# A change to a kernel

A Trainium2 kernel in raw Bass. Each change is traced through the code before it is run; then its result is given, and at the end why.

## The inputs

From the reference program:

~~~python
D_MODEL = 2048
BATCH = 1
SEQ = 256
DEPTH = 2
CHUNK = 64
Q_BLOCK = 128
HA = 8
A_NOPE = 128
A_ROPE = 64
A_V = 128
Q_RANK = 384
KV_RANK = 128
ROPE_THETA = 10000.0
HB = 4
B_DH = 64
HC = 4
C_DH = 128
LEFT_CHUNKS = 8
REL_CLIP = 256
REL_SIZE = REL_CLIP + CHUNK
MIX_WIDTH = HA * A_V + HB * 2 * B_DH + HC * C_DH
IN_SIZES = (Q_RANK, KV_RANK, A_ROPE,
            HB * 2 * B_DH, HB * 2 * B_DH, HB * 2 * B_DH,
            HC * C_DH, HC * C_DH, HC * C_DH)
IN_WIDTH = sum(IN_SIZES)
D_FF = 4 * D_MODEL
EPS = 1e-6
NEG = -1e30
DEPTH_2 = 1
N_META = 16
HEAD_DIM = 64
ATTN_WIDTH = D_MODEL // 2
N_HEADS = ATTN_WIDTH // HEAD_DIM
N_KV_HEADS = N_HEADS // 4
KV_GROUP = N_HEADS // N_KV_HEADS
KV_WIDTH = N_KV_HEADS * HEAD_DIM
SSM_WIDTH = D_MODEL - ATTN_WIDTH
SSM_GROUP_CH = 16
SSM_GROUPS = SSM_WIDTH // SSM_GROUP_CH
SSM_STATE = 64
WINDOW = 128
BLOCK = 128
PAD = BLOCK - N_META
D_FF_2 = 4 * D_MODEL
IN_WIDTH_2 = ATTN_WIDTH + 2 * KV_WIDTH + SSM_WIDTH
NORM_EPS = 1e-6
def setup_inputs(seed=0):
    out = dict(first_inputs(seed))
    for name, value in second_inputs(seed + 1).items():
        if name != "x":
            out[name + "_2"] = value
    return out
def setup_inputs(seed=0):
    import zlib
    import numpy as np
    out = dict(_drawn_inputs(seed))
    spreads = {}
    factors = {'attn_norm': 3.108,
     'q_a_norm': 8.0,
     'kv_a_norm': 8.0,
     'lambda_q2': 5.735,
     'diff_subln': 4.989,
     'rel_bias': 6.687,
     'ssm_lambda_re_2': 200.0,
     'ssm_lambda_im_2': 38.464,
     'ssm_log_step_2': 41.728,
     'ssm_b_re_2': 52.624,
     'ssm_b_im_2': 53.128,
     'ssm_c_re_2': 54.672,
     'ssm_c_im_2': 53.616}
    for name, (base, spread) in spreads.items():
        noise = np.random.default_rng([zlib.crc32(name.encode()), seed]).standard_normal(out[name].shape)
        drawn = base * np.exp(spread * noise) if base else spread * noise
        out[name] = __import__('jax').numpy.asarray(drawn.astype(out[name].dtype))
    for name, factor in factors.items():
        out[name] = (out[name] * factor).astype(out[name].dtype)
    return out
~~~

## The kernel

This version passes the check below. Parts that the changes do not touch are left out, as marked.

~~~python
from contextlib import ExitStack
import numpy as np
import concourse.bass as bass
from concourse import mybir
F32 = mybir.dt.float32
F32R = mybir.dt.float32r
ALU = mybir.AluOpType
ACT = mybir.ActivationFunctionType
AX_X = mybir.AxisListType.X
RADD = bass.bass_isa.ReduceOp.add
P = 128
D = 2048
KT = D // P
S = 256
META = 16
# ... lines 16 to 49 left out
C_IN = 15
C_MLA = 3
C_O = 8
C_UP = 8
FCH = 4
C_FFN = FCH * 2 * C_UP
C_LAYER = C_IN + C_MLA + C_O + C_FFN
R_LAYER = C_LAYER - C_MLA
C_IN2, C_GLU, C_O2 = 10, 2, 8
C_ALL = DEPTH * C_LAYER + C_IN2 + C_GLU + C_O2 + C_FFN
CW = 256
CE = KT * CW
W = 512
NC = D // W
# ... lines 64 to 90 left out
def build(nc, stream, params, tables, tables2, cbias, xrow, gfin, metaT, smat, out, stabs, urow, yrow):
# ... lines 92 to 100 left out
    raw = [place(f"raw{i}", [P, KT, CW]) for i in range(2)]
    hi = [place(f"w_hi{i}", [P, KT, P], F32R) for i in range(2)]
# ... lines 103 to 106 left out
    xg_hi, xg_lo = xg[:, 0], xg[:, 1]
# ... lines 108 to 114 left out
    ones = place("ones", [P, P])
# ... lines 116 to 132 left out
    def par_at(name, i=0, n=1):
        return par[:, bass.ds(COLS[name] + i, n)]
# ... lines 135 to 137 left out
    ident = table("ident")
# ... lines 139 to 259 left out
    with ExitStack() as ctx:
        bank = [ctx.enter_context(nc.psum_tensor(f"bank{i}", [P, 512], F32)) for i in range(8)]
        def sem(name):
            return ctx.enter_context(nc.semaphore(name))
        par_landed = sem("par_landed")
        ident_landed = sem("ident_landed")
# ... lines 266 to 272 stand in the diff
        evac_done = sem("evac_done")
        low_out = sem("low_out")
        folded = sem("folded")
        const_ready = sem("const_ready")
        lam_chain = sem("lam_chain")
        lam_sum = sem("lam_sum")
        lam_exp = sem("lam_exp")
        xhi_ready = sem("xhi_ready")
        xlo_ready = sem("xlo_ready")
        sq_ready = sem("sq_ready")
        xt_done = sem("xt_done")
# ... lines 284 to 410 left out
        TILES_LAYER = 2 * R_LAYER
# ... lines 412 to 417 left out
        C2_LAYER = C_LAYER // 2
# ... lines 419 to 429 left out
        SSM_HALVES = {5: (0,), 6: (1,), 7: (2,), 8: (3,), 9: (4,), 10: (5,), 11: (6, 7), 12: (8,), 13: (9,), 14: (10, 11),
                      15: (12,), 16: (13,), 17: (14, 15)}
        SSM_SPLITS = {7: 0, 9: 1, 11: 2, 12: 3, 14: 4, 15: 5, 17: 6, 18: 7}
        SSM_ADDED = {9: 0, 12: 1, 15: 2, 18: 3}
        SSM_SUMS = 6
# ... lines 435 to 440 stand in the diff
        END = -1
        def gated_tiles(t):
            return [4 * (t // 2) + 2 * e + t % 2 for e in range(2)]
        def evacuated(T):
            return T + 6
        def pair_free(T, c):
            return evacuated(T - 3) if c == 0 else evacuated(T - 5)
        def bank_free(T, t):
            return evacuated(T - t - (5 if t < 2 else 1))
        def multiplied(T):
            return T + 3
        def lo_count(T, half):
            return 2 * T + half + 9
        def chunk_landed(c2):
# ... lines 455 to 472 stand in the diff
                    for i in range(2):
                        load_behind(l * R_LAYER + 2 * q + i, l * C_LAYER + 2 * q + i + 2, i)
                load_behind(l * R_LAYER + C_IN - 1, l * C_LAYER + C_IN + 1, 0)
                sp.wait_ge(uq_done, 14 * l + RAW0_FREE)
                load(l * C_LAYER + 18, 0)
                sp.wait_ge(uq_done, 14 * l + RAW0_FREE + 1)
                sp.dma_start(unread[:], stream[l * C_LAYER + 17][:, CE - 32:]).then_inc(landed[1], 16)
                sp.wait_ge(uq_done, 14 * l + RAW1_FREE)
                load(l * C_LAYER + 19, 1)
                c0, R0 = l * C_LAYER + 20, l * R_LAYER + C_IN
                def pair(n, between=None):
                    load_behind(R0 + n, c0 + n, 0)
                    if between is not None:
                        between()
                    load_behind(R0 + n + 1, c0 + n + 1, 1)
                def load_matrices(i):
                    sp.dma_start(sbc[:], smat[i]).then_inc(smat_landed, 16)
                def first_matrices():
                    sp.wait_ge(olo_ready, OTHERS * l + OTHERS)
                    sp.wait_ge(onlo_ready, HB * l + HB)
                    load_matrices(4 * l)
                def store_tables(i):
                    sp.wait_ge(tabs_out, i + 1)
                    sp.dma_start(stabs[i][:, 0:TAB_F], tabs[:]).then_inc(tabs_stored, 16)
                    sp.dma_start(stabs[i][:, TAB_F:TAB_ALL].rearrange("p (e j n) -> p e j n", e=2, j=PT),
# ... lines 498 to 501 left out
                with sp.Fori(0, 5) as q:
                    pair(6 + 2 * q)
                with sp.Fori(0, FCH - 1) as f:
                    def tables_and_matrices():
                        store_tables(4 * l + f)
                        load_matrices(4 * l + f + 1)
                    pair(16 + 16 * f, tables_and_matrices)
                    with sp.Fori(0, 7) as q:
                        pair(18 + 16 * f + 2 * q)
# ... lines 511 to 516 stand in the diff
            def load_drive(i):
                sp.dma_start(drv[i % 2][:].rearrange("p e j n -> p (e j n)"), stabs[i][:, TAB_E:TAB_TRIG]).then_inc(drv_landed[i % 2], 16)
            def load_trig(i):
# ... lines 520 to 526 stand in the diff
            load_drive(0)
            load_trig(0)
            load_drive(1)
            load_trig(1)
            chunk(2)
            load_readout(0)
            sp.wait_ge(u_landed[0], 16)
            load_trig(2)
            load_readout(1)
            sp.wait_ge(u_landed[1], 16)
            for s in range(1, 12):
                if 0 <= s - 2 and s < T2:
                    sp.wait_ge(bu_done, s - 1)
                    load_drive(s)
                if s % 2 == 1 and s < 10:
                    chunk((s + 1) // 2 + 2)
                if 0 <= s - 3 and s < T2:
                    sp.wait_ge(state_ready, s - 2)
                    load_trig(s)
                if 0 <= s - 4 and s - 2 < T2:
                    sp.wait_ge(y_done, s - 3)
                    load_readout(s - 2)
            with sp.Fori(0, (C_ALL - B2 - 8) // 2) as q:
                for i in range(2):
                    load_behind(R2 + 6 + 2 * q + i, B2 + 8 + 2 * q + i, i)
            T_LAST = T_FFN2 + 2 * T_UP * FCH - T_UP
            for c in range(NC):
                for m in range(2):
                    sp.wait_ge(evac_done, evacuated(T_LAST + 4 * c + 2 * m + 1))
                    sp.dma_start(out[:, m, W * c:W * c + W], x[:, m, W * c:W * c + W]).then_inc(stored, 16)
            sp.wait_ge(stored, 32 * NC)
        @block.tensor
        def _(pe):
            pe.sem_inc(tile_done, 2)
            def mm(o, a, b, start, stop):
                return pe.matmul(o, a, b, start=start, stop=stop, skip_group_check=True)
            def row_with_meta(b, j, k):
                mm(bank[b][:, 0:L2], hi[j][:, k, :], xg[:, 0, k, :], k == 0, False)
                mm(bank[b][:, 0:L2], hi[j][:, k, :], xg[:, 1, k, :], False, False)
                return mm(bank[b][:, 0:L2], lo[j][:, k, :], xg[:, 0, k, :], False, k == KT - 1)
            def paired_row(b, j, k):
                o = bank[b][:, 0:2 * S].rearrange("p (e n) -> p e n", e=2)
                mm(o, hi[j][:, k, :], xg[:, :, k, META:], k == 0, False)
                return mm(bank[b][:, 0:S], lo[j][:, k, :], xg[:, 0, k, META:], False, k == KT - 1)
            def tile(T, b, j, before=None, free=None, row=paired_row, counts=1):
                pe.wait_ge(evac_done, evacuated(T - 4) if free is None else free)
                for h in range(2):
                    pe.wait_ge(lo_ready, lo_count(T, h))
                    for k in range(8 * h, 8 * h + 8):
                        if before is not None:
                            before(k)
                        last = row(b, j, k)
                last.then_inc(tile_done, counts)
            wide_hi, wide_lo = ([v[j][:].rearrange("p k n -> p (k n)").rearrange("p (k n) -> p k n", n=W) for j in range(2)]
                                for v in (hi, lo))
            def last_wide(T, c, k0):
                for m in range(2):
                    for i in range(4):
                        if m == 0 and i % 2 == 0:
                            pe.wait_ge(lo_ready, lo_count(T, i // 2))
                        k = (k0 + 12 + i) % KT
# ... lines 588 to 593 left out
            def wide(T, c, t, k0, before=None):
                if t == 0:
                    pe.wait_ge(evac_done, pair_free(T, c))
                for i in range(4):
                    if i % 2 == 0:
                        pe.wait_ge(lo_ready, lo_count(T, i // 2))
                    k = (k0 + 4 * t + i) % KT
# ... lines 601 to 609 left out
            def wide_values(T, t, free):
                def row(i, m):
                    k = 4 * t + i
                    x_hi, x_lo = (xg[:, e, k, META + P * m:META + P * m + P] for e in range(2))
                    mm(bank[m][:], x_hi, wide_hi[t % 2][:, i, :], k == 0, False)
                    mm(bank[m][:], x_hi, wide_lo[t % 2][:, i, :], False, False)
                    return mm(bank[m][:], x_lo, wide_hi[t % 2][:, i, :], False, k == KT - 1)
                pe.wait_ge(lo_ready, lo_count(T, 0))
                for m in range(2):
                    if t == 0:
                        pe.wait_ge(evac_done, free[m])
                    for i in range(2):
                        row(i, m)
                pe.wait_ge(lo_ready, lo_count(T, 1))
# ... lines 624 to 627 left out
            def out_half(T, t, h, b, k0):
                pe.wait_ge(lo_ready, lo_count(T, h))
                for i in (2 * h, 2 * h + 1):
                    k = k0 + 4 * t + i
                    for m in range(2):
                        o = bank[b + m][:]
                        a_hi, a_lo = (v[:, k, P * m:P * m + P] for v in (act_hi, act_lo))
                        mm(o, a_hi, wide_hi[t][:, i, :], t == 0 and i == 0, False)
                        mm(o, a_hi, wide_lo[t][:, i, :], False, False)
# ... lines 637 to 648 stand in the diff
                    if k == 4 and turn is not None:
                        pe.wait_ge(evac_done, turn)
                        turn_x(n, NC - 1)
                    if k % 4 == 0 or k > 12:
                        pe.wait_ge(xlo_ready, KT * n + (k + 4 if k < 12 else k + 1))
                return wait
            def spread(i):
                pe.wait_ge(xlo_ready, 2 * KT * i + KT)
                pe.wait_ge(diag_ready, i + 1)
                mm(bank[4][:, 0:S], ones[:], diag[:].rearrange("p m n -> p (m n)"), True, True).then_inc(spread_done, 1)
            def widened(Tb, k0, n=None, before=None, tables=None):
                for c in range(NC):
                    for t in range(4):
# ... lines 662 to 665 left out
                        if n is not None and c and t == 0:
                            if c == 1 and tables is not None:
                                pe.wait_ge(tabs_out, tables)
                            pe.wait_ge(evac_done, evacuated(Tb + 4 * c - 1))
                            turn_x(n, c - 1)
            def ups(Tb, n=None):
                for t in range(4):
                    tile(Tb + t, t, t % 2, residual_ready(n, evacuated(Tb - 1)) if n is not None and t == 0 else None,
# ... lines 674 to 677 left out
            def ssm_tables(i):
                pe.wait_ge(mats_ready, i + 1)
                for e in range(2):
                    for j in range(PT):
                        pe.transpose(bank[4 + e][:, P * j:P * j + P], gmat[:, e, j, :], ident)
# ... lines 683 to 687 left out
            def ffn(T0, H0, n, n_next=None, i0=None):
# ... lines 689 to 698 left out
                    ups(T0 + 2 * T_UP * f)
                    if i0 is not None:
                        ssm_tables(i0 + f)
                    widened(T0 + 2 * T_UP * f + T_UP, 0, None, hidden_ready(f))
                ups(T0 + 2 * T_UP * (FCH - 1))
# ... lines 704 to 717 stand in the diff
                for t in range(4):
                    wide_values(T0 + VB + t, t, (evacuated(T0 + 8), evacuated(T0 + 9)))
                for t in range(2):
                    tile(T0 + QC + t, 2 + t, t, None, evacuated(T0 + 11))
                flat = [raw[i][:].rearrange("p k n -> p (k n)") for i in range(2)]
# ... lines 723 to 725 left out
                def fill(p, between=None):
                    i = FILL_ORDER[p]
                    if p < 2:
                        pe.wait_ge(evac_done, evacuated(T0 + (VC + 3, T_O - 1)[p]))
                    else:
                        pe.wait_ge(uq_out, 14 * l + p - 1)
                    if p == 0:
                        pe.wait_ge(const_ready, 1)
                        pe.wait_ge(tab_landed, 16)
                        pe.wait_ge(cn_ready, l + 1)
                        pe.wait_ge(landed[0], chunk_landed(l * C2_LAYER + 8))
                    if p == RAW0_FREE:
                        pe.wait_ge(landed[1], chunk_landed(l * C2_LAYER + 7))
                    if i < 10:
                        for n in (2 * i, 2 * i + 1):
# ... lines 741 to 743 left out
                            for k, w in enumerate(ws):
# ... lines 745 to 751 left out
                def sums(h):
                    pe.wait_ge(osq_ready, HB * l + h + 1)
                    mm(bank[2 + h % 2][:, 256:512], ones[:], osq[:, h, :], True, True).then_inc(oss_done, 1)
                def scores(u):
# ... lines 756 to 771 left out
                    for i, (q, k) in enumerate(parts):
                        mm(s[:, 0:128], q[:, 0:128], k[:, 0:128], i == 0, i == len(parts) - 1)
                    for i, (q, k) in enumerate(parts):
# ... lines 775 to 824 left out
                for m in range(2, UNITS - MLA0 + 3):
                    unit_step(MLA0 + m, MLA0, UNITS)
                    for w in OUT_HALVES.get(m, ()):
# ... lines 828 to 832 left out
                        elif w % 4 == 0:
                            pe.wait_ge(evac_done, evacuated(T0 + T_O + w // 2 - 1))
                        out_half(T0 + T_O + w // 2, w // 2 % 2, w % 2, 2, 8)
                pe.wait_ge(pt_ready, GROUPS * l + GROUPS)
                for c in range(NC):
                    if c % 2:
                        pe.wait_ge(evac_done, evacuated(T0 + T_O + 8 + 2 * c - 3))
                    for t in range(2):
# ... lines 841 to 844 left out
                        if c and t == 0:
                            pe.wait_ge(evac_done, evacuated(T0 + T_O + 8 + 2 * c - 1))
# ... lines 847 to 858 left out
            def read_out(i):
# ... lines 860 to 863 left out
                else:
                    pe.wait_ge(evac_done, evacuated(T_B2))
# ... lines 866 to 880 left out
            for s in range(SLOTS):
# ... lines 882 to 894 left out
                if s in VT2:
                    a = VT2.index(s)
                    pe.wait_ge(kstd_ready, 2)
                    pe.wait_ge(evac_done, evacuated(T_B2 + V0 + a))
# ... lines 899 to 902 left out
                    pe.transpose(bank[3][0:META, 256:384], v2[:, a, 256:L2], ident).then_inc(v2t_done, 1)
                if s in KSW:
# ... lines 905 to 910 left out
                    mm(bank[3][64:128, 0:L2], ident[:, 0:64], k2_own[:, a, 0, :], True, True).then_inc(ks_done, 1)
# ... lines 912 to 932 left out
            def values2(h):
                pe.wait_ge(pt2_ready, h + 1)
                if h % 2 == 0:
                    pe.wait_ge(alo_ready, h // 2 - 1) if h >= 4 else pe.wait_ge(evac_done, evacuated(T_GLU - 1))
# ... lines 937 to 943 left out
                mm(o[:, S - META:S], vm2[:, c:c + 64], w[:, 0:16], False, True).then_inc(pv2_done, 1)
            def gate_half(t, e):
                T = T_GLU + t
                if e == 0:
# ... lines 948 to 952 left out
                    else:
                        pe.wait_ge(evac_done, evacuated(T - 2))
                    pe.wait_ge(lo_ready, lo_count(T, 1))
# ... lines 956 to 968 left out
            for s in range(-2, H2 + 3):
# ... lines 970 to 975 left out
                for n, g in enumerate(GATE_HALVES.get(s, ())):
# ... lines 977 to 979 left out
                for w in SSM_HALVES.get(s, ()):
                    if w == 0:
                        pe.wait_ge(slo_ready, 4)
                        pe.wait_ge(evac_done, evacuated(T_O2 - 1))
                    elif w == 2:
                        pe.wait_ge(slo_ready, T2)
                    elif w % 4 == 0:
                        pe.wait_ge(evac_done, evacuated(T_O2 + w // 2 - 1))
# ... lines 988 to 994 left out
            for c in range(NC):
                if c % 2:
                    pe.wait_ge(evac_done, evacuated(T_O2 + T2 + 2 * c - 3))
                for t in range(2):
# ... lines 999 to 1002 left out
                    if c and t == 0:
                        pe.wait_ge(evac_done, evacuated(T_O2 + T2 + 2 * c - 1))
                        turn_x(5, c - 1)
# ... lines 1006 to 1012 left out
        def _(act):
            act.dma_start(ident, tables[:, 0:P]).then_inc(ident_landed, 16)
            act.dma_start(par[:], params).then_inc(par_landed, 16)
            def split(T, c2, r, j, more=0):
                if j == 0:
                    act.wait_ge(landed[r], chunk_landed(c2))
                act.wait_ge(tile_done, T + 1)
                for h in range(2):
                    act.activation(hi[j][:, 8 * h:8 * h + 8, :], raw[r][:, 8 * h:8 * h + 8, P * j:P * j + P], ACT.Copy)\
                        .then_inc(hi_ready, 1 + more * h)
            flat_hi, flat_raw = ([v[j][:].rearrange("p k n -> p (k n)") for j in range(2)] for v in (hi, raw))
            def split_wide(T, c2, r, j):
                if j == 0:
                    act.wait_ge(landed[r], chunk_landed(c2))
                act.wait_ge(tile_done, T + 1)
# ... lines 1028 to 1037 stand in the diff
                        act.wait_ge(sq_ready, 2 * NC * n + 2 * c + m - 1)
                    act.activation(sqj[m][:], x[:, m, W * c:W * c + W], ACT.Square, accum_out=ss[:, m, c:c + 1]).then_inc(sq_ready, 1)
            def squared_final(l, c):
                for m in range(2):
                    act.wait_ge(xgf_ready, 2 * NC * l + 2 * c + m + 1)
                    act.activation(xgf[m][:], xgf[m][:], ACT.Square, accum_out=ssf[:, m, c:c + 1]).then_inc(sqf_ready, 1)
            def root(n):
                act.wait_ge(ss_ready, n + 1)
                act.activation(std, st, ACT.Sqrt, bias=eps, scale=1.0 / D).then_inc(std_ready, 1)
            def low_to(T, b, dst, counts=1):
                act.wait_ge(tile_done, multiplied(T))
                act.activation(dst, bank[b][:, S:2 * S], ACT.Copy).then_inc(low_out, counts)
            def up(T0, c2, f, q, t, H0, to_wide=False):
# ... lines 1051 to 1055 left out
                else:
                    split(T + 2, c2 + C_UP * f + q + (t // 2 + 1) // 2, (1 + t // 2) % 2, t % 2)
                act.wait_ge(evac_done, evacuated(T))
                act.activation(act_hi[:, bass.ds(4 * q + t, 1), :], hid[t][:].rearrange("p (a n) -> p a n", a=1), ACT.Copy)\
# ... lines 1060 to 1066 left out
            def widened(Tb, c2, each=None, then=split):
# ... lines 1068 to 1078 left out
            def ssm_trig_table(i):
                act.wait_ge(phase4_ready, i + 1)
                act.activation(turn_n[:], phase[:], ACT.Abs).then_inc(abs4_ready, 1)
                act.activation(sin4, phase[:], ACT.Sin, scale=TWO_PI)
                act.wait_ge(abs4_ready, i + 1)
                act.activation(cos4, turn_n[:], ACT.Sin, scale=-TWO_PI, bias=half_pi).then_inc(ssm_trig, 1)
            def ssm_tables_out(i):
                act.wait_ge(mats_built, i + 1)
                for e in range(2):
                    act.activation(tab_e[:, e, :], bank[4 + e][:], ACT.Copy)
                act.wait_ge(feed_added, i + 1)
                built = bank[6][:].rearrange("p (j n) -> p j n", j=PT)
                for q in range(STRIDE):
                    r = slice(32 * q, 32 * q + 32)
                    last = act.activation(tab_t[r, :, 32 * q:P], built[r, :, 0:P - 32 * q], ACT.Copy)
                last.then_inc(tabs_out, 1)
            def ffn(T0, c2, H0, each=None, i0=None):
# ... lines 1096 to 1103 left out
                    ssm_trig_table(i0 + FCH - 1)
                ups(T0, c2, FCH - 1, H0)
                if i0 is not None:
                    ssm_tables_out(i0 + FCH - 1)
                widened(T0 + T_FFN_LAST, c2 + C_UP * (FCH - 1) + C_UP // 2, each, None if each is None else split)
# ... lines 1109 to 1128 stand in the diff
            with act.Fori(0, DEPTH) as l:
                T0, c0 = l * TILES_LAYER, l * C2_LAYER
                root(2 * l)
                def project(j, b, counts=1):
                    low_to(T0 + j, b, proj[:, bass.ds(j, 1), :].rearrange("p a n -> p (a n)"), counts)
                for c in range(3):
                    for j in range(2):
                        project(2 * c + j, (2 * c + j) % 4)
                        split(T0 + 2 * c + j + 2, c0 + (c + 1) // 2, (c + 1) % 2, j)
                act.wait_ge(evac_done, evacuated(T0 + QT))
                act.activation(csq[:], proj[:, 0:4, :], ACT.Square).then_inc(csq_ready, 1)
                for j in range(2):
                    project(6 + j, 2 + j)
                    split(T0 + 8 + j, c0 + 2, 0, j)
                act.wait_ge(cssb_ready, l + 1)
                for i, n in enumerate((Q_RANK, KV_RANK)):
                    act.activation(cstd[:, i, :], cssb[:, i, :], ACT.Sqrt, bias=eps, scale=1.0 / n).then_inc(cstd_ready, 1)
                for j in range(2):
                    project(8 + j, j)
                    split(T0 + 10 + j, c0 + 2, 1, j)
                act.activation(dl[:], par_at("log_step", 0, PAIRS), ACT.Exp).then_inc(ssm_exp, 1)
                for q in range(2):
                    for t in range(10 + 4 * q, 14 + 4 * q):
                        if not VB <= t < VB + 4:
                            project(t, 2 + t % 2, 5 if t == VB - 1 else 1)
                        (split_wide if VB <= t + 2 < VB + 4 else split)(T0 + t + 2, c0 + (t + 2) // 4, t // 2 % 2 ^ 1, t % 2)
                    if q == 0:
                        act.wait_ge(ssm_chain, CHAIN * l + 4)
                        act.activation(mag[:], dr[:], ACT.Exp)
                        act.activation(mag4[:], dr[:], ACT.Exp, scale=float(STRIDE)).then_inc(ssm_exp, 1)
                    else:
# ... lines 1160 to 1163 left out
                        act.activation(cs[:], ab0[:], ACT.Sin, scale=-1.0, bias=half_pi).then_inc(ssm_exp, 1)
                dst = [rq[:, 0], rq[:, 1]] + [qn[:, 2 * i:2 * i + 2, :] for i in range(4)] + [kn[:, 2 * i:2 * i + 2, :] for i in range(4)]
                dst = [d.rearrange("p a n -> p (a n)") for d in dst] + [va[:, g // 2, 512 * (g % 2):512 * (g % 2) + 512] for g in range(4)]
                def fill_out(p):
                    act.wait_ge(uq_done, 14 * l + p + 1)
                    act.activation(dst[FILL_ORDER[p]], bank[(p + 1) % 2][:], ACT.Copy).then_inc(uq_out, 1)
                def sums_out(h):
                    act.wait_ge(oss_done, HB * l + h + 1)
                    act.activation(ostd[:, h, :], bank[2 + h % 2][:, 256:512], ACT.Copy).then_inc(ostd_ready, 1)
                def out_split(i):
                    split_wide(T0 + T_O + i, c0 + 9 + i // 4, i // 2 % 2, i % 2)
                def exps(u):
# ... lines 1176 to 1178 left out
                    for i, r in enumerate((slice(0, 128), slice(128, 384))):
# ... lines 1180 to 1182 left out
                def weights_out(g):
# ... lines 1184 to 1186 left out
                    act.activation(probT[g % 2][:], bank[6 + g % 2][:, 0:384], ACT.Copy).then_inc(pt_ready, 1)
                def output(g):
                    act.wait_ge(pv_done, GROUPS * l + g + 1)
                    o = bank[g % 2 if g >= 8 else 2 + g % 2][:, 0:256]
                    if g < HB:
                        act.activation(ob[:, g, :], o, ACT.Copy).then_inc(ob_ready, 1)
                        act.activation(osq[:, g, :], o, ACT.Square).then_inc(osq_ready, 1)
                    else:
                        act.activation(act_hi[:, mixed_tile(g), :], o, ACT.Copy).then_inc(ohi_ready, 1)
# ... lines 1196 to 1218 left out
                def normed_high(h):
                    act.wait_ge(on_ready, HB * l + h + 1)
                    act.activation(act_hi[:, 8 + h, :], ob[:, h, :], ACT.Copy).then_inc(onhi_ready, 1)
                for s in range(11, 17):
                    unit_step(s, 0, MLA0)
                    if s == 11:
# ... lines 1225 to 1227 left out
                        act.activation(ostd, ostd, ACT.Sqrt, bias=eps, scale=1.0 / P).then_inc(ostd_ready, 1)
# ... lines 1229 to 1259 left out
                act.activation(xg_hi[:, :, 0:META], mg[:], ACT.Copy).then_inc(meta_hi, 1)
# ... lines 1261 to 1267 left out
            act.activation(rstd[:, 0:META], rstd[:, 0:META], ACT.Sqrt, bias=eps, scale=1.0 / D).then_inc(mstd_ready, 1)
            act.wait_ge(ss_ready, 5)
            act.activation(std, sf, ACT.Sqrt).then_inc(std_ready, 1)
            act.activation(xstd, st, ACT.Sqrt, bias=eps, scale=1.0 / D).then_inc(xstd_ready, 1)
# ... lines 1272 to 1277 left out
            def feed(i):
                act.wait_ge(evac_done, evacuated(T_B2 + i))
# ... lines 1280 to 1283 left out
            def y_out(i):
# ... lines 1285 to 1287 left out
                act.activation(ys[i % 2][:], bank[2][:, 0:MT], ACT.Copy).then_inc(ys_ready, 1)
# ... lines 1289 to 1300 left out
            def gelu_tangent():
                act.wait_ge(gelu_in, 2)
                act.activation(gbuf[:], gbuf[:], ACT.Tanh, scale=float(np.sqrt(2.0 / np.pi))).then_inc(gelu_tanh, 1)
# ... lines 1304 to 1308 left out
            def query_squares(t):
                act.wait_ge(evac_done, evacuated(T_B2 + Q0 + t))
                act.activation(sq8[:, t, :], q2[:, t, :], ACT.Square).then_inc(qsq_ready, 1)
            for s in range(SLOTS):
# ... lines 1313 to 1318 left out
                if s - 1 in KSS:
                    a = KSS.index(s - 1)
                    act.wait_ge(kss_done, a + 1)
                    act.activation(ks[:, a, :], bank[3][:, 0:L2], ACT.Sqrt, bias=eps, scale=1.0 / HD2).then_inc(kstd_ready, 1)
                if s - 1 in VT2:
# ... lines 1324 to 1327 left out
                    act.activation(vm2[0:META, 128 * a:128 * a + 128], bank[3][0:META, 256:384], ACT.Copy).then_inc(v2t_out, 1)
                if s - 1 in KSW:
# ... lines 1330 to 1333 left out
                    act.activation(k2_high[64:128, a, :], bank[3][64:128, 0:L2], ACT.Copy).then_inc(ks_ready, 1)
# ... lines 1335 to 1339 left out
                if s + 1 in KSS:
                    a = KSS.index(s + 1)
                    act.wait_ge(evac_done, evacuated(T_B2 + K0 + a))
# ... lines 1343 to 1365 left out
            def gated_high(t):
                for n in gated_tiles(t):
                    act.activation(act_hi[:, n, :], gbuf[:, n, :], ACT.Copy, scale=par_at("ssm2_g", n)).then_inc(shi_ready, 1)
                    act.activation(sq8[:, n, :], gbuf[:, n, :], ACT.Square).then_inc(ssq_ready, 1)
            def half_root(i, b, e):
                act.wait_ge((ssum_done, asum_done)[i], 1)
                act.activation(hstd[:, i, :], bank[b][:, 0:2], ACT.Sqrt, bias=e[:], scale=1.0 / W2).then_inc(hroot_ready, 1)
            def heads_out(j):
                act.wait_ge(pv2_done, 2 * j + 2)
                one = bank[j % 2][:, 0:S]
                act.activation(act_hi[:, T2 + j, :], one, ACT.Copy, scale=par_at("attn2_g", j)).then_inc(ahi_ready, 1)
                act.activation(sqa[:, j, :], one, ACT.Square).then_inc(asq_ready, 1)
            def exps2(h):
# ... lines 1379 to 1381 left out
                for i, r in enumerate((slice(0, 145), slice(145, SBW))):
# ... lines 1383 to 1385 left out
            def weights2_out(h):
# ... lines 1387 to 1389 left out
                act.activation(pT2[h % 2][0:META, 0:32], bank[6 + h % 2][0:META, 0:32], ACT.Copy)
                act.activation(pT2[h % 2][:, 32:416], bank[6 + h % 2][:, 32:416], ACT.Copy).then_inc(pt2_ready, 1)
# ... lines 1392 to 1407 left out
            def before_mlp2(c):
                gained(5, c, "mlp2_g", 0)
                squared(5, c)
            for c in range(NC):
                for t in range(2):
# ... lines 1413 to 1416 left out
                    else:
                        split(T + 2, C2_B2 + 6 + i // 4, i // 2 % 2, t)
# ... lines 1419 to 1426 left out
        def _(dve):
            dve.sem_inc(lo_ready, 8)
            dve.sem_inc(evac_done, 5)
            def split(T, r, j):
                for h in range(2):
                    dve.wait_ge(hi_ready, 2 * T + h + 1)
                    dve.tensor_tensor(lo[j][:, 8 * h:8 * h + 8, :], raw[r][:, 8 * h:8 * h + 8, P * j:P * j + P],
                                      hi[j][:, 8 * h:8 * h + 8, :].bitcast(F32), ALU.subtract).then_inc(lo_ready, 1)
            flat_hi, flat_lo, flat_raw = ([v[j][:].rearrange("p k n -> p (k n)") for j in range(2)] for v in (hi, lo, raw))
            def split_wide_half(T, r, j, h):
                dve.wait_ge(hi_ready, 2 * T + h + 1)
                dve.tensor_tensor(flat_lo[j][:, 1024 * h:1024 * h + 1024], flat_raw[r][:, 2048 * j + 1024 * h:2048 * j + 1024 * h + 1024],
                                  flat_hi[j][:, 1024 * h:1024 * h + 1024].bitcast(F32), ALU.subtract).then_inc(lo_ready, 1)
            def split_half(T, r, j, h, counts=1):
# ... lines 1441 to 1450 stand in the diff
                dve.tensor_reduce(st, ss[:], AX_X, ALU.add).then_inc(ss_ready, 1)
            def rooted(n):
                dve.wait_ge(std_ready, n + 1)
                dve.reciprocal(rs, std).then_inc(rs_ready, 1)
            def spread(i, between):
                dve.wait_ge(rs_ready, 3 * i + 1)
                for m in range(2):
                    last = dve.tensor_scalar(diag[:, m, :], ident, rs[:, m:m + 1], None, ALU.mult)
# ... lines 1459 to 1461 left out
                dve.tensor_copy(rstd[:, META:], bank[4][:, 0:S]).then_inc(rstd_ready, 1)
# ... lines 1463 to 1467 left out
            def added(T, c, square=None, by_half=False):
# ... lines 1469 to 1471 left out
                for m in range(2):
                    one = x[:, m, W * c:W * c + W]
# ... lines 1474 to 1480 left out
            def widened(Tb, each=None, then=split_half, square=None):
                for c in range(NC):
                    for t in range(4):
# ... lines 1484 to 1486 left out
                        for h in range(2):
                            if i < 16:
                                split_wide_half(Tb + i, i // 2 % 2, i % 2, h)
# ... lines 1490 to 1499 left out
            def up(T0, F0, f, q, t, to_wide=False):
# ... lines 1501 to 1504 left out
                for h in range(2):
# ... lines 1506 to 1508 left out
                    if to_wide:
                        split_wide_half(T + 2, 0, t % 2, h)
                    else:
                        split_half(T + 2, (1 + t // 2) % 2, t % 2, h)
# ... lines 1513 to 1522 left out
            def ffn(T0, F0, n, each=None, i0=None):
# ... lines 1524 to 1529 left out
                if i0 is not None:
                    ssm_feedthrough(i0 + FCH - 1)
                widened(T0 + T_FFN_LAST, each, None if each is None else split_half, n)
            dve.wait_ge(par_landed, 16)
# ... lines 1534 to 1545 stand in the diff
            dve.wait_ge(lam_chain, 3)
            dve.tensor_tensor(nlam[:], lamd[:], par_at("laminit", 0, DEPTH), ALU.subtract).then_inc(lam_chain, 1)
            with dve.Fori(0, DEPTH) as l:
                T0 = l * TILES_LAYER
                def split_ahead(t, h):
                    r, e = t // 2 % 2 ^ 1, t % 2
                    if t + 2 in (*range(VB, VB + 4), *range(VC, VC + 4)):
                        split_wide_half(T0 + t + 2, r, e, h)
                    else:
                        split_half(T0 + t + 2, r, e, h, 3 if t + 2 == ROT and h else 1)
                def project(t, b, counts=1):
# ... lines 1557 to 1562 left out
                    dve.tensor_tensor(one, one, rstd[:, META:], ALU.mult).then_inc(evac_done, 2 if t == ROT else 1)
# ... lines 1564 to 1577 left out
                def first_tile():
                    fold(T0, 0, F_LAYER * l + 1, proj[:, 0, :])
                    split(T0 + 2, 1, 0)
# ... lines 1581 to 1588 left out
                for j in range(QT + 1):
                    g = par_at("qa_g", l * QT + j) if j < QT else par_at("kva_g", l)
# ... lines 1591 to 1672 left out
                for j in range(12):
                    if j == 0:
                        dve.wait_ge(evac_done, evacuated(T0 + QB + 3))
# ... lines 1676 to 1743 left out
            def query_tile(i):
# ... lines 1745 to 1748 left out
                dve.tensor_tensor(q2[:, i, :], q2[:, i, :], rstd[:, META:], ALU.mult).then_inc(evac_done, 1)
# ... lines 1750 to 1929 left out
        def _(pool):
# ... lines 1931 to 1938 left out
            pool.memset(eps, EPS).then_inc(const_ready, 1)
# ... lines 1940 to 1952 left out
            pool.tensor_tensor(par_at("attn_g", DEPTH * KT, KT), par_at("final_g", 0, KT), par_at("mix2_g", 0, KT), ALU.mult)\
                .then_inc(gain_ready, 1)
            pool.partition_all_reduce(rstd[:, 0:META], msum[:], P, RADD).then_inc(mss_ready, 1)
# ... lines 1956 to 2090 left out
            def hidden(T0, H0, f):
                with pool.Fori(0, C_UP // 2) as q:
                    for t in range(4):
                        H = H0 + T_UP * f + 4 * q + t
                        pool.wait_ge(evac_done, evacuated(T0 + 2 * T_UP * f + 4 * q + t))
# ... lines 2096 to 2099 left out
            for l in range(DEPTH):
# ... lines 2101 to 2114 left out
                def high_keys():
                    pool.wait_ge(evac_done, evacuated(T0 + KB + 3))
# ... lines 2117 to 2121 left out
                pool.wait_ge(evac_done, evacuated(T0 + ROT))
# ... lines 2123 to 2154 left out
                for c in range(NC):
                    for m in range(2):
                        if c:
                            pool.wait_ge(sqf_ready, 2 * NC * l + 2 * c + m - 1)
                        pool.wait_ge(evac_done, evacuated(T0 + T_FFN + T_FFN_LAST + 4 * c + 3))
# ... lines 2160 to 2162 left out
            pool.tensor_tensor(qk_g[:], par_at("q2_g"), par_at("k2_g"), ALU.mult).then_inc(mg_ready, 1)
# ... lines 2164 to 2167 left out
            pool.tensor_scalar(hb_glu[:], par_at("b_glu", 0, T2), 0.5, None, ALU.mult).then_inc(ssm_const, 1)
# ... lines 2169 to 2184 left out
            pool.wait_ge(evac_done, evacuated(T_GLU - 1))
            for i in range(2):
                pool.memset(pT2[i][:, 0:32], 0.0)
            for h in range(H2):
# ... lines 2189 to 2193 left out
                pool.tensor_copy(sb2[h % 2][:, SBW - 1:SBW], par_at("sinks", h)).then_inc(bias2_ready, 1)
# ... lines 2195 to 2213 left out
def feature_major(a):
    n, d = a.shape
    return a.T.reshape(d // P, P, n).transpose(1, 0, 2)
def columns(v):
    return v.reshape(-1, P).T
def chunks(w):
    return w.reshape(KT, P, -1, CW).transpose(2, 1, 0, 3).reshape(-1, P, CE)
def latent_chunk(q, kv):
    c = np.zeros((1, P, CE), np.float32)
    c[0, :, :QT * 768] = q.reshape(QT, P, 768).transpose(1, 0, 2).reshape(P, -1)
    c[0, :, QT * 768:QT * 768 + HA * P] = kv.reshape(P, -1)
    return c
def wide_chunks(w):
    return w.reshape(2, 8, P, -1, W).transpose(3, 0, 2, 1, 4).reshape(-1, P, CE)
def half_chunks(w):
    return w.reshape(2, 8, P, NC, W).transpose(0, 3, 2, 1, 4).reshape(-1, P, CE)
def by_channel(v, axis):
    n = v.shape[axis]
    order = np.arange(n).reshape(-1, PT, P // PT).transpose(0, 2, 1).ravel()
# ... lines 2233 to 2236 left out
def weight_stream(a):
    parts = []
    r0, rh = Q_RANK + KV_RANK, A_ROPE // 2
    for l in range(DEPTH):
        w = a["w_in"][l]
        rotary = np.tile(w[:, r0:r0 + A_ROPE], (1, 2))
        qb, kb, vb, qc, kc, vc = np.split(w[:, r0 + A_ROPE:], 6, 1)
        parts += [chunks(np.concatenate([w[:, :r0], qb, kb], 1)), wide_chunks(vb), chunks(np.concatenate([qc, kc], 1)), wide_chunks(vc),
                  chunks(np.concatenate([rotary, np.zeros((D, P), np.float32)], 1))]
        w = a["w_uq"][l].reshape(Q_RANK, HA, A_NOPE + A_ROPE)
        halves = [w[:, :, A_NOPE + rh * e:A_NOPE + rh * e + rh].reshape(Q_RANK, -1) for e in range(2)]
        w = np.concatenate(halves + [w[:, :, :A_NOPE].reshape(Q_RANK, -1)], 1)
        kv = a["w_ukv"][l].reshape(KV_RANK, HA, A_NOPE + A_V)
        parts += [latent_chunk(w[:, 768:], kv[:, :, :A_NOPE]), latent_chunk(w[:, :768], kv[:, :, A_NOPE:]), np.zeros((1, P, CE), np.float32)]
        parts.append(half_chunks(np.roll(a["w_o"][l], -1024, axis=0)))
        parts += ffn_chunks(a["w_up"][l], a["w_down"][l])
    w = a["w_in_2"][0]
    q, k, v, u = np.split(w, [W2, W2 + KV2 * HD2, W2 + 2 * KV2 * HD2], 1)
    parts += [chunks(by_channel(u, 1)), chunks(k), chunks(v), chunks(q)]
    parts.append(by_channel(by_channel(a["w_glu_2"][0], 0), 1).reshape(T2, P, 2, 512).transpose(2, 1, 0, 3).reshape(2, P, CE))
    w = np.concatenate([by_channel(a["w_out_2"][0][W2:], 0), a["w_out_2"][0][:W2]], 0)
# ... lines 2258 to 2263 stand in the diff
    m = np.zeros((P, NPAR), np.float32)
    def put(name, v, i=0):
        m[:v.shape[0], COLS[name] + i:COLS[name] + i + v.shape[1]] = v
    for l in range(DEPTH):
        put("attn_g", columns(a["attn_norm"][l]), l * KT)
        put("mlp_g", columns(a["mlp_norm"][l]), l * KT)
# ... lines 2270 to 2272 left out
        for i, n in enumerate(("lambda_q1", "lambda_k1", "lambda_q2", "lambda_k2")):
# ... lines 2274 to 2283 left out
    put("ssm_d4", np.tile(a["ssm_d_2"][0].reshape(PAIRS, 32).T, (STRIDE, 1)))
    put("b_glu", columns(by_channel(a["b_glu_2"][0], 0)))
    put("lam_re", a["ssm_lambda_re_2"][0].reshape(PAIRS, P).T)
    put("lam_im", a["ssm_lambda_im_2"][0].reshape(PAIRS, P).T)
    put("log_step", np.repeat(a["ssm_log_step_2"][0].reshape(PAIRS, 2), P // 2, axis=1).T)
    put("sinks", np.tile(a["attn_sinks_2"][0][None], (P, 1)))
    return m
def shape_tables():
# ... lines 2292 to 2298 left out
    put("ident", np.eye(P))
# ... lines 2300 to 2311 left out
    q = np.concatenate([np.tile(i[:, None] + META, (1, 144)), np.tile(i[:, None] + META + 128, (1, 272))], 1)
    k = np.concatenate([np.arange(144), np.arange(272)])[None, :]
    seen = (k <= q) & ((k < META) | (q - k < WINDOW))
# ... lines 2315 to 2332 left out
def arrays_of(inputs):
    a = {k: np.asarray(v) for k, v in inputs.items()}
    t, t2 = shape_tables()
    return {
        "stream": weight_stream(a), "params": small_params(a), "tables": t, "tables2": t2, "cbias": band_bias(a["rel_bias"]),
        "xrow": np.ascontiguousarray(a["x"][0].reshape(2, P, D).transpose(1, 0, 2)), "gfin": np.tile(a["final_norm"][None], (P, 1)),
# ... lines 2339 to 2353 left out
~~~

## The check

Each version is built for the chip and then run in the instruction-level simulator with its race detector on. The run must end, and the outputs must be finite and agree with the reference within bounds. A version can fail by a data race, a semaphore race, a deadlock, NaN or inf, wrong values, a read of memory that it has not written, or a refusal by the build. The simulator fills memory that was never written with NaN and refuses most reads of bytes that still belong to an earlier tile.

## Change 1, to the kernel above

~~~diff
--- before.py
+++ after.py
@@ -266,7 +266,7 @@
         tab_landed = sem("tab_landed")
         x_landed = [sem(f"x_landed{i}") for i in range(4)]
         landed = [sem(f"landed{i}") for i in range(2)]
-        half_landed = sem("half_landed")
+        first_landed = [sem(f"first_landed{i}") for i in range(2)]
         hi_ready = sem("hi_ready")
         lo_ready = sem("lo_ready")
         tile_done = sem("tile_done")
@@ -435,6 +435,7 @@
         FILLS = {11: (2,), 12: (3, 4), 13: (5, 6), 14: (7,), 15: (8, 9)}
         FILL_ORDER = (0, 1, 2, 10, 11, 12, 13, 6, 3, 4, 5, 7, 8, 9)
         RAW0_FREE, RAW1_FREE = 7, 14
+        WARM_FIRST, WARM_STEP = 7, 2
         OUT_HALVES = {2: (0, 1), 3: (2, 3), 4: (4, 5), 5: (6, 7), 6: (8, 9), 7: (10, 11), 8: (12, 13), 9: (14,), 10: (15,)}
         OUT_SPLITS = {3: 2, 4: 3, 5: 4, 6: 5, 7: 6, 8: 7, 9: 8, 11: 9}
         OUT_ADDED = {4: 0, 6: 1, 8: 2, 11: 3}
@@ -455,18 +456,18 @@
             return 16 * c2 + 16
         @block.sync
         def _(sp):
-            for c in range(NC):
-                sp.dma_start(x[:, :, W * c:W * c + W], xrow[:, :, W * c:W * c + W]).then_inc(x_landed[c], 16)
+            first = raw[0][:].rearrange("p k n -> p (k n)")
+            for h in range(2):
+                for c in (2 * h, 2 * h + 1):
+                    sp.dma_start(x[:, :, W * c:W * c + W], xrow[:, :, W * c:W * c + W]).then_inc(x_landed[c], 16)
+                sp.dma_start(first[:, 1024 * h:1024 * h + 1024], stream[0][:, 1024 * h:1024 * h + 1024]).then_inc(first_landed[h], 16)
+            sp.dma_start(first[:, 2048:], stream[0][:, 2048:]).then_inc(landed[0], 16)
             def load(c, i):
                 sp.dma_start(raw[i][:], stream[c].rearrange("p (k n) -> p k n", k=KT)).then_inc(landed[i], 16)
             def load_behind(R, c, i):
                 sp.wait_ge(lo_ready, 4 * R + 12)
                 load(c, i)
             with sp.Fori(0, DEPTH) as l:
-                sp.wait_ge(lo_ready, 4 * (l * R_LAYER - 2) + 12)
-                for h, at_half in enumerate((half_landed, landed[0])):
-                    sp.dma_start(raw[0][:, 8 * h:8 * h + 8, :], stream[l * C_LAYER][:, 2048 * h:2048 * h + 2048].rearrange("p (k n) -> p k n", n=CW))\
-                        .then_inc(at_half, 16)
                 load_behind(l * R_LAYER - 1, l * C_LAYER + 1, 1)
                 sp.dma_start(cbias_sb[:], cbias[l]).then_inc(cb_landed, 16)
                 with sp.Fori(0, (C_IN - 1) // 2) as q:
@@ -511,6 +512,7 @@
                 pair(16 + 16 * (FCH - 1), lambda: store_tables(4 * l + FCH - 1))
                 for q in range((C_LAYER - 20 - 66) // 2):
                     pair(66 + 2 * q)
+                load_behind((l + 1) * R_LAYER - 2, (l + 1) * C_LAYER, 0)
             B2, R2 = DEPTH * C_LAYER, DEPTH * R_LAYER
             def chunk(c):
                 load_behind(R2 + c - 2, B2 + c, c % 2)
@@ -520,7 +522,6 @@
                 sp.dma_start(trig[i % 3][:].rearrange("p a n -> p (a n)"), stabs[i][:, TAB_TRIG:TAB_T]).then_inc(trig_landed[i % 3], 16)
             def load_readout(i):
                 sp.dma_start(rdo[i % 2][:], stabs[i][:, TAB_T:TAB_ALL]).then_inc(rdo_landed[i % 2], 16)
-            chunk(0)
             chunk(1)
             sp.wait_ge(tabs_stored, 32 * T2 + 1)
             sp.wait_ge(tile_done, multiplied(T_B2 - 1))
@@ -637,12 +638,12 @@
                         last = mm(o, a_lo, wide_hi[t][:, i, :], False, t == 1 and i == 3)
                 if h == 1:
                     last.then_inc(tile_done, 1)
-            def turn_x(n, c):
+            def turn_x(n, c, b=4, free=-3):
                 for k in range(4 * c, 4 * c + 4):
-                    if c:
-                        pe.wait_ge(xlo_ready, KT * n + k - 3)
+                    if c and b:
+                        pe.wait_ge(xlo_ready, KT * n + k + free)
                     for m in range(2):
-                        last = pe.transpose(bank[4 + k % 4][:, P * m:P * m + P], x[:, m, P * k:P * k + P], ident)
+                        last = pe.transpose(bank[b + k % 4][:, P * m:P * m + P], x[:, m, P * k:P * k + P], ident)
                     last.then_inc(xt_done, 1)
             def residual_ready(n, turn=None):
                 def wait(k):
@@ -704,14 +705,27 @@
                 if i0 is not None:
                     ssm_tables(i0 + FCH - 1)
                 widened(T0 + T_FFN_LAST, 0, n_next, hidden_ready(FCH - 1), END if n_next is None else None if i0 is None else i0 + FCH)
+            def keep_warm(n):
+                for _ in range(n):
+                    mm(bank[4][:, 0:P], ones[:], ones[:], True, True)
+            pe.wait_ge(const_ready, 1)
+            keep_warm(WARM_FIRST)
             pe.wait_ge(ident_landed, 16)
-            for c in range(NC):
-                pe.wait_ge(x_landed[c], 16)
-                turn_x(0, c)
+            pe.wait_ge(x_landed[0], 16)
+            turn_x(0, 0)
+            pe.wait_ge(x_landed[1], 16)
+            turn_x(0, 1, 0)
+            for k in range(KT // 2):
+                pe.wait_ge(xlo_ready, k + 1)
+                if k < 6:
+                    keep_warm(WARM_STEP)
+            pe.wait_ge(x_landed[2], 16)
+            turn_x(0, 2, 4, -7)
+            pe.wait_ge(x_landed[3], 16)
             for l in range(DEPTH):
                 T0 = l * TILES_LAYER
                 for t in range(VB):
-                    tile(T0 + t, t % 4, t % 2, residual_ready(2 * l, evacuated(T0 - 1) if l else None) if t == 0 else None,
+                    tile(T0 + t, t % 4, t % 2, residual_ready(2 * l, evacuated(T0 - 1)) if t == 0 else None,
                          bank_free(T0 + t, t) if t < 4 else None)
                     if t == 1:
                         spread(l)
@@ -1028,10 +1042,10 @@
                 for h in range(2):
                     act.activation(flat_hi[j][:, 1024 * h:1024 * h + 1024], flat_raw[r][:, 2048 * j + 1024 * h:2048 * j + 1024 * h + 1024],
                                    ACT.Copy).then_inc(hi_ready, 1)
-            def gained(n, c, gain, g0):
+            def gained(n, c, gain, g0, b=4):
                 for k in range(4 * c, 4 * c + 4):
                     act.wait_ge(xt_done, KT * n + k + 1)
-                    act.activation(xg_hi[:, k, META:], bank[4 + k % 4][:, 0:S], ACT.Copy, scale=par_at(gain, g0 + k)).then_inc(xhi_ready, 1)
+                    act.activation(xg_hi[:, k, META:], bank[b + k % 4][:, 0:S], ACT.Copy, scale=par_at(gain, g0 + k)).then_inc(xhi_ready, 1)
             def squared(n, c, first=False):
                 for m in range(2):
                     if not first:
@@ -1109,20 +1123,23 @@
             act.wait_ge(par_landed, 16)
             act.wait_ge(const_ready, 1)
             act.activation(std[:, 0:1], eps, ACT.Square)
-            for c in range(NC - 1):
-                if c < 2:
-                    act.wait_ge(x_landed[c], 16)
-                    squared(0, c, c == 0)
-                gained(0, c, "attn_g", 0)
-            act.wait_ge(half_landed, 16)
-            act.activation(hi[0][:, 0:8, :], raw[0][:, 0:8, 0:P], ACT.Copy).then_inc(hi_ready, 1)
-            gained(0, NC - 1, "attn_g", 0)
+            def split_first(j, h):
+                act.activation(flat_hi[j][:, 1024 * h:1024 * h + 1024], flat_raw[0][:, 2048 * j + 1024 * h:2048 * j + 1024 * h + 1024],
+                               ACT.Copy).then_inc(hi_ready, 1)
+            gained(0, 0, "attn_g", 0)
+            gained(0, 1, "attn_g", 0, 0)
+            act.wait_ge(first_landed[0], 16)
+            split_first(0, 0)
+            gained(0, 2, "attn_g", 0)
+            act.wait_ge(first_landed[1], 16)
+            split_first(0, 1)
+            gained(0, 3, "attn_g", 0)
             act.wait_ge(landed[0], 16)
-            act.activation(hi[0][:, 8:KT, :], raw[0][:, 8:KT, 0:P], ACT.Copy).then_inc(hi_ready, 1)
-            split(1, 0, 0, 1)
-            for c in range(2, NC):
+            split_first(1, 0)
+            split_first(1, 1)
+            for c in range(NC):
                 act.wait_ge(x_landed[c], 16)
-                squared(0, c)
+                squared(0, c, c == 0)
             act.dma_start(tab[:, P:], tables[:, P:]).then_inc(tab_landed, 16)
             act.wait_ge(lam_sum, 1)
             act.activation(lame[:], lams[:], ACT.Exp).then_inc(lam_exp, 1)
@@ -1441,10 +1458,10 @@
                 dve.wait_ge(hi_ready, 2 * T + h + 1)
                 dve.tensor_tensor(lo[j][:, 8 * h:8 * h + 8, :], raw[r][:, 8 * h:8 * h + 8, P * j:P * j + P],
                                   hi[j][:, 8 * h:8 * h + 8, :].bitcast(F32), ALU.subtract).then_inc(lo_ready, counts)
-            def gained(n, c, gain, g0):
+            def gained(n, c, gain, g0, b=4):
                 for k in range(4 * c, 4 * c + 4):
                     dve.wait_ge(xhi_ready, KT * n + k + 1)
-                    dve.scalar_tensor_tensor(out=xg_lo[:, k, META:], in0=bank[4 + k % 4][:, 0:S], scalar=par_at(gain, g0 + k),
+                    dve.scalar_tensor_tensor(out=xg_lo[:, k, META:], in0=bank[b + k % 4][:, 0:S], scalar=par_at(gain, g0 + k),
                                              in1=xg_hi[:, k, META:].bitcast(F32), op0=ALU.mult, op1=ALU.subtract).then_inc(xlo_ready, 1)
             def summed(n):
                 dve.wait_ge(sq_ready, 2 * NC * n + 2 * NC)
@@ -1534,12 +1551,14 @@
             pairs = par_at("lamv", 0, DEPTH * 4).rearrange("p (l e v) -> p l e v", l=DEPTH, e=2)
             dve.tensor_tensor(lamp[:], pairs[:, :, :, 0], pairs[:, :, :, 1], ALU.mult).then_inc(lam_chain, 1)
             dve.tensor_tensor(gsub[:], par_at("subln", 0, DEPTH), par_at("laminit", DEPTH, DEPTH), ALU.mult).then_inc(lam_chain, 1)
-            for c in range(NC - 1):
-                gained(0, c, "attn_g", 0)
-            split_half(0, 0, 0, 0)
-            gained(0, NC - 1, "attn_g", 0)
-            split_half(0, 0, 0, 1)
-            split(1, 0, 1)
+            gained(0, 0, "attn_g", 0)
+            gained(0, 1, "attn_g", 0, 0)
+            split_wide_half(0, 0, 0, 0)
+            gained(0, 2, "attn_g", 0)
+            split_wide_half(0, 0, 0, 1)
+            gained(0, 3, "attn_g", 0)
+            for h in range(2):
+                split_wide_half(1, 0, 1, h)
             dve.wait_ge(ident_landed, 16)
             dve.wait_ge(lam_exp, 1)
             dve.tensor_tensor(lamd[:], lame[:, :, 1], lame[:, :, 0], ALU.subtract).then_inc(lam_chain, 1)
@@ -2258,6 +2277,7 @@
     parts.append(half_chunks(w))
     parts += ffn_chunks(a["w_up_2"][0], a["w_down_2"][0])
     s = np.concatenate(parts, 0)
+    s[0] = s[0].reshape(P, KT, 2, P).transpose(0, 2, 1, 3).reshape(P, CE)
     assert s.shape[0] == C_ALL
     return s
 def small_params(a):
~~~

### Trace

1. Hunks in order.
 - `half_landed` becomes `first_landed[0..1]`.
 - `WARM_FIRST, WARM_STEP = 7, 2` is added.
 - SP prologue: x quarters are interleaved with three DMAs of stream[0] into raw[0] (flat 0:1024, 1024:2048, 2048:).
 - SP loop: the per-layer two-half load goes from the head. `load_behind((l + 1) * R_LAYER - 2, (l + 1) * C_LAYER, 0)` stands at the tail, and `chunk(0)` goes.
 - `turn_x` gains `b` and `free`.
 - PE prologue: `keep_warm` writes bank 4, quarter 1 is turned into banks 0-3, and quarter 3 moves into tile 0.
 - ACT and DVE: `gained` gains `b`; the first splits use flat slices; the ACT squares move later.
 - Host: s[0] is permuted.

2. Host layout of chunk 0. `reshape(P, KT, 2, P).transpose(0, 2, 1, 3)` puts tile j at flat 2048*j, with k-block k at 128*k. `split_first(j, h)` reads 2048*j + 1024*h for 1024 elements, which is k = 8h..8h+7 of tile j. It writes flat_hi[j] at 1024*h, the same k. PE reads `hi[j][:, k, :]`, at flat 128*k. DVE's `split_wide_half(0, 0, 0, h)` and `(1, 0, 1, h)` use the same offsets. The reshape after a transpose makes a copy, so the assignment does not overwrite its own source. Only s[0] changes; layer 1's chunk 90 keeps the plain layout with its ordinary split.

3. Does each read of raw[0] wait for its bytes? ACT waits first_landed[0] at 16 for 0:1024, first_landed[1] at 16 for 1024:2048, and landed[0] at 16 for the rest. Each DMA has its own semaphore here, and the Trainium skill's DMA page says only the full 16 means landed. DVE reads raw behind hi_ready 1, 2, 3, 4, which ACT posts after those waits. All three ranges are covered.

4. Counts. hi_ready: four increments, against waits 2T+h+1 = 1, 2, 3, 4. lo_ready: 8 + 4 = 12; PE needs lo_count(0,0)=9, (0,1)=10, (1,0)=11, (1,1)=12. Chunk 2's `load_behind(0, 2, 0)` waits 12, after every read of chunk 0. The removed tile_done wait inside `split(1, 0, 0, 1)` asked for 2, which `pe.sem_inc(tile_done, 2)` gave at the start; hi[1] has no earlier reader.

5. Layer boundary in SP. C_LAYER = 15+3+8+64 = 90 and R_LAYER = 87. The tail pairs 66 and 68 load chunks 20+66..20+69 = 86..89, behind R = 81..84. The new load is chunk 90 behind R = 85, then the next trip loads chunk 91 behind R = 86. The removed head load waited for 4*(87-2)+12, the same number. On the last trip it is chunk 180 behind R = 172, exactly the removed `chunk(0)` with R2 = 174. Index 180 is below C_ALL = 264. landed[0] takes 16 per even chunk: 45 before chunk 90, and chunk_landed(45) = 736 = 46*16. At layer 0 the head load is gone and its landed[0] increment comes from the third prologue DMA, so no count shifts. `load_behind(-1, 1, 1)` waits 8, given by `dve.sem_inc(lo_ready, 8)`.

6. Is any other `half_landed` use left? The printed uses are replaced; unprinted lines cannot be checked, but they are marked as untouched.

7. PE warm-up. Operands `ones` are [P, P] F32, output bank[4][:, 0:128] is in one bank: legal. `pe.wait_ge(const_ready, 1)` precedes it. The memset of `ones` is in lines not printed. The increment rides on the later-printed eps memset, after omitted Pool lines. Earlier, `spread` also read `ones` with no direct Pool wait, reaching it through ACT's waits, the const_ready wait among them, which fits `ones` standing before eps but does not prove it. This stays a small uncertainty.

8. Bank 4 during the stepped warm-up. Could `keep_warm(2)` overwrite the transposed k = 0 before it is read? The first trip waits xlo_ready ≥ 1. DVE posts that after reading bank 4, and itself waited for xhi_ready 1, so ACT has read it too. Until k = 8 nobody reads bank 4 again. Trips k = 1..5 write the same idle bank; k = 6, 7 only wait. There is no concurrent reader to collide with.

9. Banks 0-3. `turn_x(0, 1, 0)` writes k = 4..7 to banks 0..3; `if c and b` skips the wait, and these banks are fresh. ACT and DVE both call `gained(0, 1, "attn_g", 0, 0)`, reading bank[k % 4]. Tile 0 later overwrites bank 0, and its bank_free(0,0) = evacuated(-5) = 1 gives no protection. The loop before it ends at xlo_ready ≥ 8, which covers k = 4..7, so banks 0..3 are drained for tiles 0..3.

10. Banks 4-7 again. `turn_x(0, 2, 4, -7)`: k = 8 waits 1, k = 11 waits 4, the last readers of those banks; 8 has been reached anyway. Quarter 3 runs at k == 4 of tile 0: turn = evacuated(-1) = 5, given by `dve.sem_inc(evac_done, 5)`. There k = 12..15 wait xlo 9..12, the readers of k = 8..11. x_landed[3] was awaited before. xt_done stays in order 1..16, so ACT's waits k+1 match.

11. Cycle test. Tile 0, h = 0 needs lo_ready 9: DVE's split (0,0) follows its first two quarters, and ACT's split_first(0,0) follows the same two; neither needs quarter 2. The turn of quarter 2 precedes tile 0. At k = 4 PE needs xlo 12 at most: ACT and DVE `gained(0, 2)` need xt_done 9..12, already issued. ACT's split_first(0,0) before it needs only a DMA. At k = 8 lo_ready 10 needs split_first(0,1), before `gained(0, 3)`. At k = 12 on, xlo 13..16 need xt_done 13..16, issued at k = 4. Nothing closes a loop.

12. Squares. All four quarters are now squared after split_first(1,1), each behind x_landed[c]; c = 0 is `first`, later ones wait 2c+m-1. Eight sq_ready increments remain, as `summed(0)` expects at 8. The x writers come after the residual products. ACT's root(0) follows the squares, and DVE's lam_exp wait is met by ACT after them without needing DVE's sums.

13. Layer 1 on PE: the turn argument is the same evacuated(T0-1), and default b = 4, free = -3 reproduce the old waits.

14. Weighing. The riskiest new access is tile 0 writing bank 0 over the transposed k = 4; `pe.wait_ge(xlo_ready, k + 1)` up to 8 closes it. Next is the warm-up on bank 4, closed by its trip at k = 0. What remains is the unseen position of the `ones` memset. No fault follows from the printed lines, so the forecast is that the version passes.

Verdict before the run: it passes the check (chance of passing: 87 in 100).

### Result

The version passed the check. It also gave the right result on a Trainium2 chip.

## Why change 1 passed

A near version failed with a data race:

~~~text
PsumBankConflict: PSUM bank conflict (core 0): PE WRITE(bank3) and the earlier Activation READ(bank3) both use PSUM bank 3, partitions 0-31, and nothing orders them: the earlier instruction is Activation instruction #11 and engine PE is only synchronized with Activation instructions through #4.
Prior Instruction I-13966 : ACT Activation wait:S[xt_done]>=8 out=[dt.float32r@xg_63_set+1920:[[8704, 128], [1, 256]]] in=[dt.float32@bank3_set:[[512, 128], [1, 256]], 0, dt.float32@par_66_set+7:[[320, 128], [1, 1]], 0] func=ActivationFunctionType.Copy  update:S[xhi_ready]++1
[cut]
~~~

From that version to this one:

~~~diff
--- before.py
+++ after.py
@@ -708,5 +708,5 @@
             def keep_warm(n):
                 for _ in range(n):
-                    mm(bank[7 if n > WARM_STEP else 3][:, 384:512], ones[:], ones[:], True, True)
+                    mm(bank[4][:, 0:P], ones[:], ones[:], True, True)
             pe.wait_ge(const_ready, 1)
             keep_warm(WARM_FIRST)
~~~

The place most easily broken is the warm-up matmul issued while ACT and DVE still drain the transposes of the first two quarters. Here `mm(bank[4][:, 0:P], ...)` follows `pe.wait_ge(xlo_ready, k + 1)`. Bank 4 holds only k = 0 of those eight transposes, and xlo_ready 1 comes from DVE's read of k = 0, itself issued behind ACT's xhi_ready 1. Both readers are finished before the first stepped write. The next content of bank 4 is k = 8, turned by PE itself later.

The near version wrote bank 3, columns 384:512, in the stepped calls. Bank 3 holds k = 7 from `turn_x(0, 1, 0)`. Its message names ACT's read of bank3 behind `xt_done>=8` as instruction #11, with PE synchronized only through #4. #11 is k = 7, so #4 is k = 0: the writer is likely the first stepped matmul, after xlo_ready 1.

ACT reads columns 0:256, so the two accesses share no byte. The deciding rule is the message's and the Trainium skill's PSUM page: accesses by two engines are guarded by bank and quadrant, not by address. The later reuse of banks 0-3 by the tiles is held by the same loop's last wait, xlo_ready 8.

The trace in hindsight. The forecast was right. Step 8 decided it: it asked whether `keep_warm(2)` can overwrite k = 0 and closed this with xlo_ready ≥ 1 through DVE and ACT. Step 9 did the same for banks 0-3, which the near version broke by writing bank 3 at the first trip.

Recounted: chunk 90 waits behind R = 85, the last trip gives R = 172 and chunk 180, landed[0] needs 736, and k = 8..11 wait xlo 1..4.

Step 7 rested on left-out Pool lines for the memset of `ones`. The pass settles for the simulator that `ones` is written and ordered before PE reads it. It also settles step 6's doubt about other uses of `half_landed`, since the build succeeded.

To carry over. When filler matmuls are added between transposes and their evacuation, list which k still sits unread in the target bank at each trip, and check that the wait reached by then covers that k's readers. Separate columns of one bank do not help.
